# A change to a kernel

A Trainium2 kernel in Tile. Each change is traced through the code before it is run; then its result is given, and at the end why.

## The inputs

From the reference program:

~~~python
D_MODEL = 1024
BATCH = 1
SEQ = 2048
DEPTH = 1
D_MIX = D_MODEL
D_GLA = D_MIX // 2
D_MLA = D_MIX - D_GLA
GLA_HEADS = 4
GLA_DV = D_GLA // GLA_HEADS
GLA_DK = GLA_DV // 2
GLA_QK = GLA_HEADS * GLA_DK
GLA_GATE_RANK = 16
GLA_TAU = 16.0
GLA_CHUNK = 64
MLA_HEADS = 4
MLA_DV = D_MLA // MLA_HEADS
MLA_D_NOPE = 128
MLA_D_ROPE = 64
MLA_Q_RANK = 256
MLA_KV_RANK = 128
ROPE_THETA = 10000.0
Q_BLOCK = 128
RMS_EPS = 1e-6
LN_EPS = 1e-5
DEEPNORM_ALPHA = (2.0 * DEPTH) ** 0.25
DEEPNORM_BETA = (8.0 * DEPTH) ** -0.25
IN_SPLITS = (GLA_QK, GLA_QK, D_GLA, D_GLA, GLA_GATE_RANK, GLA_GATE_RANK,
             MLA_Q_RANK, MLA_KV_RANK, MLA_D_ROPE, D_MLA)
IN_COLS = sum(IN_SPLITS)
kernel_name = "hymba_gla_mla_deepnorm_encoder"
~~~

The reference program's inputs, by name, type and shape:

~~~text
x: float32 [1, 2048, 1024]
positions: int32 [1, 2048]
w_in: float32 [1, 1024, 2528]
gla_wg2_fwd: float32 [1, 16, 256]
gla_bg_fwd: float32 [1, 256]
gla_wg2_bwd: float32 [1, 16, 256]
gla_bg_bwd: float32 [1, 256]
gla_norm_g: float32 [1, 128]
mla_q_norm_g: float32 [1, 256]
mla_w_uq: float32 [1, 256, 768]
mla_kv_norm_g: float32 [1, 128]
mla_w_ukv: float32 [1, 128, 1024]
w_out: float32 [1, 1024, 1024]
ln_g: float32 [1, 1024]
ln_b: float32 [1, 1024]
~~~

## The kernel

This version passes the check below. Parts that the changes do not touch are left out, as marked.

~~~python
import math
from contextlib import ExitStack, contextmanager
import numpy as np
import concourse.bass as bass
import concourse.tile as tile
from concourse import mybir
F32 = mybir.dt.float32
F32R = mybir.dt.float32r
I32 = mybir.dt.int32
AF = mybir.ActivationFunctionType
ALU = mybir.AluOpType
AX = mybir.AxisListType
PSUM = bass.MemoryType.PSUM
DRAM = bass.MemoryType.DRAM
P = 128
# ... lines 16 to 23 left out
QB = 512
NQB = S // QB
# ... lines 26 to 40 left out
PLACE = dict(
# ... lines 42 to 53 left out
    tot=11.2,
    tsum=12.04,
    rcp=13.55,
    keep=14.21,
    oh=12.34,
    ol=12.99,
    y=16.55,
    yc=16.9,
# ... lines 62 to 304 left out
class K:
    def __init__(self, tc, ins, out):
        self.tc, self.nc, self.ins, self.out = tc, tc.nc, ins, out
    def hi(self, dst, src, eng="act"):
        nc = self.nc
        if eng == "act":
            return nc.scalar.activation(dst, src, AF.Copy).ins
# ... lines 312 to 322 left out
    def in_order(self, last, engines=None):
# ... lines 324 to 326 left out
        n = next(k for k in reversed(range(len(traced))) if traced[k] is end) + 1
# ... lines 328 to 338 left out
    def rsqrt_a(self, pool, u, n, name, ps=None):
        nc = self.nc
        l, t, r = (pool.tile([P, n], F32, tag=f"rs_{i}{n}", name=f"{name}_{i}") for i in "ltr")
        if ps is None:
# ... lines 343 to 379 left out
    def load_x(self, c, name, n=1, parts=1):
        xs = []
        for j in range(n):
            xf = self.xfp.tile([P, NK, P], F32, tag="xf", name=f"{name}f{n * c + j}", bufs=2)
            for k in range(0, NK, NK // parts):
                ks = slice(k, k + NK // parts)
# ... lines 386 to 388 left out
    def split_x(self, pool, xs, c, name, eng="pool", parts=1):
# ... lines 390 to 392 left out
        for j, xf in enumerate(xs):
            for k in range(0, NK, NK // parts):
                ks = slice(k, k + NK // parts)
# ... lines 396 to 398 left out
    def run(self):
        tc, nc, ins = self.tc, self.nc, self.ins
        with ExitStack() as top:
            cp = top.enter_context(tc.tile_pool(name="const", bufs=1))
            self.cp = cp
            dp = top.enter_context(tc.tile_pool(name="scr", bufs=1, space=DRAM))
# ... lines 405 to 408 left out
            self.qa_s = [[dp.tile([P, H, QB], F32, name=f"q{p}_s{b}") for p in "hl"] for b in range(NQB)]
            self.qr_s = [[dp.tile([H, 64, QB], F32, name=f"r{p}_s{b}") for p in "hl"] for b in range(NQB)]
            self.gm_s = [dp.tile([P, H, QB], F32, name=f"gm_s{b}") for b in range(NQB)]
            self.oa_s = [dp.tile([P, H, P], F32, name=f"oa_s{c}") for c in range(NCH)]
            self.rope_s = [dp.tile([P, NCH, n, 32], F32, name=f"rope_s{n}") for n in (1, 2)]
            self.r_s = [dp.tile([1, H, QB], F32, name=f"r_s{b}") for b in range(NQB)]
            self.ob_s = [dp.tile([P, H, QB], F32, name=f"ob_s{b}") for b in range(NQB)]
            ident = cp.tile([P, P], F32, name="ident")
            self.ident = ident
# ... lines 418 to 432 left out
            self.wz = top.enter_context(tc.tile_pool(name="wz", bufs=2 * NK + 1, reuse_waits="tile"))
# ... lines 434 to 450 left out
    def rope_angles(self, pos_i, pos_f, invf, hpi):
        V = self.nc.vector
# ... lines 453 to 464 left out
        m1, rest = _trunc(big, 11)
        m2, rest = _trunc(rest, 11)
        m3, m4 = _trunc(rest, 11)
# ... lines 468 to 473 left out
        p1, rest = _trunc(twopi, 15)
        p2, p3 = _trunc(rest, 15)
# ... lines 476 to 493 left out
    def rope_tables(self, hpi):
        tc, nc, V = self.tc, self.nc, self.nc.vector
        keep = tc.keep_in_program_order
        keep(nc.scalar.activation(self.sin[:, :, 1, :], self.sin[:, :, 1, :], AF.Sin))
        keep(nc.scalar.activation(self.cos, self.cos, AF.Sin, scale=-1.0, bias=hpi))
        keep(nc.scalar.preload_act_table_set(EXP_LN))
# ... lines 500 to 502 left out
    def sweep_a(self):
        tc, nc, ins, cp = self.tc, self.nc, self.ins, self.cp
        with ExitStack() as ctx:
# ... lines 506 to 527 left out
            with tc.tile_pool(name="sta", bufs=1, reuse_waits="tile") as sta:
# ... lines 529 to 533 left out
                for g, (c0, n) in enumerate(A_GROUPS):
# ... lines 535 to 544 left out
                    if g == 0:
                        nc.sync.dma_start(self.ident, ins["ident"])
# ... lines 547 to 560 left out
            for i in range(NCH + 1):
# ... lines 562 to 580 left out
                if prev is not None:
                    steps = {(0, 4): ["qk"], (1, 3): ["kt"], (1, 7): ["intra"], (2, 3): ["state"], (2, 7): ["av"]}
                own = {(1, 2): ["lrT"], (1, 5): ["z"]} if i else {(1, 7): ["lrT"], (2, 1): ["z"]}
                for g, (c0, n) in enumerate(A_GROUPS):
# ... lines 585 to 588 left out
                    for k in range(NK):
                        self.mm3(pt[:, :n], xh[:, k, 0], xl[:, k, 0], W[k][0][:, c0:c0 + n],
                                 W[k][1][:, c0:c0 + n], start=(k == 0), stop=(k == NK - 1))
                        for nm in steps.get((g, k), ()):
                            getattr(self, "ga_" + nm)(prev)
                        for nm in own.get((g, k), ()):
# ... lines 595 to 628 left out
    def gate(self, c, xh, xl, pool, wide=False):
# ... lines 630 to 636 left out
        late = pool is self.wl
        u = self.silu(pool, pg, [P, 512], "ub" if late else "gs", f"{c}")
        (self.nc.gpsimd if late else self.store(c)).dma_start(self.u_s[c], u)
    def store(self, c):
        return self.nc.gpsimd if c in STORE_POOL else self.nc.sync
    def t512(self, d, name, dt=F32, bufs=1):
        return d["g1"].tile([P, H, P], dt, tag=name, name=f"{name}_{d['c']}", bufs=bufs)
    def ga_lrT(self, d):
        nc, c = self.nc, d["c"]
        tp = d["tr"].tile([P, 512], F32, tag="tr", name=f"lrT{c}")
        nc.tensor.transpose(tp[:98, :P], d["lr"].bitcast(F32), self.ident)
        d["lrT"] = d["g1"].tile([98, P], F32R, tag="lrT", name=f"lrTs{c}")
        self.hi(d["lrT"], tp[:98, :P])
    def ga_z(self, d):
        nc, c = self.nc, d["c"]
        V, Ac = nc.vector, nc.scalar
# ... lines 653 to 658 left out
        Ac.activation(za, z3, AF.Abs)
        Ac.activation(za, za, AF.Exp, scale=-1.0)
        Ac.activation(za, za, AF.Ln, bias=1.0)
# ... lines 662 to 675 left out
        Ac.activation(E2, b, AF.Exp, scale=-TAU_INV)
        Ac.activation(b, b, AF.Exp, scale=TAU_INV)
        Ac.activation(self.cw[:, c], cl, AF.Exp, scale=TAU_INV)
        d.update(E1=b, E2=E2)
    def ga_qk(self, d):
        nc, c = self.nc, d["c"]
        V = nc.vector
# ... lines 683 to 685 left out
        for h in range(H):
            nc.tensor.transpose(qT[:, h], d["q2"][:, h].rearrange("p a d -> p (a d)"), self.ident)
        kT = d["tr"].tile([P, H, P], F32, tag="tr", name=f"kT{c}")
        for h in range(H):
            nc.tensor.transpose(kT[:, h], d["k2"][:, h].rearrange("p a d -> p (a d)"), self.ident)
# ... lines 691 to 694 left out
        self.store(c).dma_start(self.qd_s[c], f2(qd))
        for r, j in ((slice(0, 64), 0), (slice(64, 128), 1)):
# ... lines 697 to 703 left out
    def ga_kt(self, d):
        nc, c = self.nc, d["c"]
        kt = d["tr"].tile([P, H, P], F32, tag="tr", name=f"kt{c}")
        for h in range(H):
            nc.tensor.transpose(kt[:, h], d["kd"][:, h], self.ident)
# ... lines 709 to 713 left out
    def ga_intra(self, d):
# ... lines 715 to 719 left out
        nc.scalar.activation(At, Ap[:, :, 1], AF.Copy)
# ... lines 721 to 726 left out
    def ga_av(self, d):
# ... lines 728 to 735 left out
        nc.scalar.activation(oi, Op[:, :, 1], AF.Copy)
        nc.vector.tensor_tensor(oi, Op[:, :, 0], oi, ALU.add)
        self.store(c).dma_start(self.oi_s[c], oi.rearrange("p h t -> p (h t)"))
    def ga_state(self, d):
# ... lines 740 to 748 left out
        nc.scalar.activation(Us, Up[:, :, 1], AF.Copy)
        V.tensor_tensor(Us, Up[:, :, 0], Us, ALU.add)
        lo, up = slice(0, 64), slice(64, 128)
        col = lambda j, r: cw[r, j, :, None].to_broadcast([64, H, P])
        G.tensor_tensor(Us, Us, cw[:, 1, :, None].to_broadcast([P, H, P]), ALU.mult)
        self.store(c).dma_start(self.su_s[c][lo], f2(Us)[lo])
        Sm = self.t512(d, "Sm")
        G.tensor_tensor(Sm[up], Sb[up], col(0, up), ALU.mult)
        self.store(c).dma_start(self.su_s[c][up], f2(Sm)[up])
# ... lines 758 to 786 left out
    def sweep_c(self):
        with ExitStack() as ctx:
# ... lines 789 to 798 left out
            def put(n, st, fn, *a, j=None):
                last = st == len(steps) - 1
                p = PLACE_C[n]
                p = (last and PLACE_C_LAST.get(n)) or (not st and PLACE_C_FIRST.get(n)) or p
                todo.append((st + (p if j is None else p[j]), len(todo), fn, a))
# ... lines 804 to 832 left out
    def su_wS(self):
        nc, gq, wqr = self.nc, self.gq, self.wqr
        nc.scalar.activation(gq, gq, AF.Copy, scale=QK_SCALE)
        for ct in range(2):
            nc.scalar.activation(wqr[:, ct], wqr[:, ct], AF.Copy, scale=gq[:, ct:ct + 1])
# ... lines 838 to 879 left out
    def of_step(self, s):
        return s["st"] // 2, slice((s["st"] % 2) * 256, (s["st"] % 2) * 256 + 256)
# ... lines 882 to 919 left out
    def c_sqm(self, d):
        sq = self.w1.tile([P, 256], F32, tag="sqm", name=f"sqm{d['c']}")
        ss = d["ssm"] = self.sm.tile([P, 2], F32, tag="ssm", name=f"ssm{d['c']}")
        Ac = self.nc.scalar
        Ac.activation(sq, d["pm"][:, 0:256], AF.Square, accum_out=ss[:, 0:1])
        Ac.activation(sq[:, 0:P], d["pm"][:, 256:384], AF.Square, accum_out=ss[:, 1:2])
# ... lines 926 to 933 left out
    def c_cq(self, d):
        d["cq"] = self.w1.tile([P, 256], F32, tag="cq", name=f"cq{d['c']}")
        self.nc.scalar.activation(d["cq"], d["pm"][:, 0:256], AF.Copy, scale=d["rm"][:, 0:1])
    def c_ckv(self, d):
        d["ckv"] = self.w1.tile([P, P], F32, tag="ckv", name=f"ckv{d['c']}")
        self.nc.scalar.activation(d["ckv"], d["pm"][:, 256:384], AF.Copy, scale=d["rm"][:, 1:2])
# ... lines 940 to 953 left out
    def c_tm(self, d):
        tp = d["tm"] = self.tr.tile([P, 4, P], F32, tag="tr", name=f"tm{d['c']}")
        for i, src in enumerate((d["cq"][:, 0:P], d["cq"][:, P:2 * P], d["ckv"],
                                 d["krs"].rearrange("p a d -> p (a d)").bitcast(F32))):
            self.nc.tensor.transpose(tp[:, i], src, self.ident)
# ... lines 959 to 984 left out
    def c_tq(self, d):
        tq = d["tq"] = self.tr.tile([P, 4, P], F32, tag="tr", name=f"tq{d['c']}")
        for pr in range(2):
            self.nc.tensor.transpose(tq[:, pr], d["qr"][:, 2 * pr:2 * pr + 2].rearrange("p h d -> p (h d)"), self.ident)
# ... lines 989 to 1013 left out
    def c_M(self, d):
        cw = self.cw[0:64, d["c"]]
        self.nc.gpsimd.tensor_tensor(d["SU"][0:64], d.get("Sf", self.Sf), cw[:, 0, :, None].to_broadcast([64, H, P]),
# ... lines 1017 to 1038 left out
    def c_ss(self, d):
        V = self.nc.vector
# ... lines 1041 to 1051 left out
    def c_ot(self, d):
        d["ot"] = self.tr.tile([P, H, P], F32, tag="tr", name=f"ot{d['c']}")
        for h in range(H):
            self.nc.tensor.transpose(d["ot"][:, h], d["og"][:, h], self.ident)
    def c_oT(self, d):
        d["oT"] = self.w1.tile([P, H, P], F32, tag="oT", name=f"oT{d['c']}")
        self.nc.scalar.activation(d["oT"], d["ot"], AF.Copy, scale=self.gn_c[:, 0:1])
    def c_soT(self, d):
        self.nc.sync.dma_start(self.oa_s[d["c"]], d["oT"])
    def rope(self, dst, src, c, n):
        V = self.nc.vector
# ... lines 1063 to 1079 left out
    def attention(self):
        tc, nc = self.tc, self.nc
        mm = nc.tensor.matmul
        V, G, Ac = nc.vector, nc.gpsimd, nc.scalar
        NP = NKT // 2
        with ExitStack() as ctx:
            qp = self.wz
            sp = ctx.enter_context(tc.tile_pool(name="sp", bufs=NP + 4, reuse_waits="tile"))
            bp = ctx.enter_context(tc.tile_pool(name="bp", bufs=2, reuse_waits="tile"))
            bank = lambda n, bufs=1: ctx.enter_context(tc.tile_pool(name=n, bufs=bufs, space=PSUM, reuse_waits="tile"))
            pM, pO, pX, pA, pS = bank("pM"), bank("pO"), bank("pX"), bank("pA"), bank("pS", 2)
            blocks = [(h, b) for b in range(NQB) for h in range(H)]
            nb = len(blocks)
            stt = [dict(s=[None] * NP) for _ in blocks]
            def fetch(i):
                h, b = blocks[i]
                q = stt[i]["q"] = []
                for p, src in zip("hl", self.qa_s[b]):
                    q.append(qp.tile([P, QB], F32R, tag="wz", name=f"q{p}{i}"))
                    nc.sync.dma_start(q[-1].bitcast(F32), src[:, h])
                for p, src in zip("hl", self.qr_s[b]):
                    q.append(qp.tile([P, QB], F32R, tag="wz", name=f"r{p}{i}"))
                    for r in (slice(0, 64), slice(64, 128)):
                        nc.sync.dma_start(q[-1][r].bitcast(F32), src[h])
            def scores(i, j):
                d = stt[i]
                qh, ql, rh, rl = d["q"]
                ps = d["ps", j] = pS.tile([P, 2, QB], F32, tag="pS", name=f"pS{i}_{j}")
# ... lines 1108 to 1114 left out
            def copy(i, j):
                d = stt[i]
                d["s"][j] = sp.tile([P, 2, QB], F32, tag="s", name=f"s{i}_{j}")
                Ac.activation(d["s"][j], d["ps", j], AF.Copy)
            def smax(i, j):
                d = stt[i]
                s = d["s"][j]
                ps = d.pop(("ps", j))
                src = s if i == 0 else ps
                if j == 0:
                    d["rm"] = bp.tile([P, QB], F32, tag="rm", name=f"rm{i}", bufs=1)
                    V.tensor_tensor(d["rm"], src[:, 0], s[:, 1], ALU.max)
                else:
                    for e in range(2):
                        V.tensor_tensor(d["rm"], src[:, e], d["rm"], ALU.max)
            def tmax(i):
                d = stt[i]
                d["x"] = pX.tile([P, 4, P], F32, tag="x", name=f"mx{i}")
                for e in range(4):
                    nc.tensor.transpose(d["x"][:, e], d["rm"][:, e * P:(e + 1) * P], self.ident)
            def rmax(i):
                d = stt[i]
                d["mc"] = bp.tile([P, 4], F32, tag="mc", name=f"mc{i}")
                V.tensor_reduce(d["mc"], d["x"], AX.X, ALU.max)
            def bmax(i):
                d = stt[i]
                d["mb"] = pM.tile([P, QB], F32, tag="mb", name=f"mb{i}")
                for e in range(4):
                    nc.tensor.transpose(d["mb"][:, e * P:(e + 1) * P], d["mc"][:, e:e + 1].to_broadcast([P, P]),
                                        self.ident)
            def sub(i, j):
                d = stt[i]
                s = d["s"][j]
                V.tensor_tensor(s, s, d["mb"][:, None, :].to_broadcast([P, 2, QB]), ALU.subtract)
            def exp(i, j):
                s = stt[i]["s"][j]
                Ac.activation(s, s, AF.Exp)
            def phi(i, j):
                d = stt[i]
                d["ph", j] = bp.tile([P, 2, QB], F32R, tag="ph", name=f"ph{i}_{j}", bufs=3)
                self.hi(d["ph", j], d["s"][j])
            def plo(i, j):
                d = stt[i]
                d["pl", j] = bp.tile([P, 2, QB], F32R, tag="pl", name=f"pl{i}_{j}", bufs=3)
                self.lo(d["pl", j], d["s"][j], d["ph", j], "pool")
            def acc0(i):
                d = stt[i]
                d["ap"] = pA.tile([P, QB], F32, tag="ap", name=f"ap{i}")
                Ac.activation(d["ap"], d["s"][SUM_DVE[0]][:, 0], AF.Copy)
            def acc(i, j):
                d = stt[i]
                s = d["s"][j]
                if j in SUM_DVE or i == nb - 1:
                    for e in range(2):
                        if j != SUM_DVE[0] or e:
                            V.tensor_tensor(d["ap"], d["ap"], s[:, e], ALU.add)
                elif j == SUM_POOL[1]:
                    d["as"] = bp.tile([P, 2, QB], F32, tag="acc", name=f"acc{i}", bufs=1)
                    G.tensor_tensor(d["as"], d["s"][SUM_POOL[0]], s, ALU.add)
                else:
                    G.tensor_tensor(d["as"], d["as"], s, ALU.add)
            def pv(i, j):
                d = stt[i]
                if j == 0:
                    d["o"] = pO.tile([P, QB], F32, tag="o", name=f"o{i}")
                ph, pl = d.pop(("ph", j)), d.pop(("pl", j))
                for e in range(2):
                    kt = 2 * j + e
                    self.mm3(d["o"], self.vh[:, kt], self.vl[:, kt], ph[:, e], pl[:, e],
                             start=(kt == 0), stop=(kt == NKT - 1))
            def tot(i):
                d = stt[i]
                if i == nb - 1:
                    d["as"] = bp.tile([P, 2, QB], F32, tag="acc", name=f"acc{i}", bufs=1)
                    V.tensor_copy(d["as"][:, 0], d["ap"])
                    return
                V.tensor_tensor(d["ap"], d["ap"], d["as"][:, 1], ALU.add)
                V.tensor_tensor(d["as"][:, 0], d["ap"], d["as"][:, 0], ALU.add)
            def tsum(i):
                d = stt[i]
                d["x"] = pX.tile([P, 4, P], F32, tag="x", name=f"sx{i}")
                for e in range(4):
                    nc.tensor.transpose(d["x"][:, e], d["as"][:, 0, e * P:(e + 1) * P], self.ident)
            def rcp(i):
                d = stt[i]
                rc = bp.tile([P, 4], F32, tag="rc", name=f"rc{i}")
# ... lines 1201 to 1210 stand in the diff
                self.hi(d["oh"], d["o"])
            def ol(i):
                d = stt[i]
                d["ol"] = bp.tile([P, QB], F32R, tag="ofl", name=f"ofl{i}", bufs=1)
                self.lo(d["ol"], d["o"], d["oh"])
            def y(i):
                h, b = blocks[i]
                d = stt[i]
                d["y"] = pX.tile([P, QB], F32, tag="x", name=f"y{i}")
                hs = slice(h * P, (h + 1) * P)
                self.mm3(d["y"], wv_h[:, hs], wv_l[:, hs], d["oh"], d["ol"])
            def yc(i):
                h, b = blocks[i]
                t = bp.tile([P, QB], F32, tag="ofl", name=f"yc{i}", bufs=1)
                Ac.activation(t, stt[i]["y"], AF.Copy)
                nc.sync.dma_start(self.ob_s[b][:, h], t)
            fetch(0)
            fetch(1)
            wv = bp.tile([P, H * P], F32, tag="ofl", name="wvf", bufs=1)
            nc.sync.dma_start(wv, self.ins["wv"])
            wv_h = bp.tile([P, H * P], F32R, name="wv_h", bufs=1)
            wv_l = bp.tile([P, H * P], F32R, name="wv_l", bufs=1)
            Ac.activation(wv, wv, AF.Copy, scale=self.gkv_c[:, 0:1])
            self.hi(wv_h, wv)
            self.lo(wv_l, wv, wv_h, "pool")
            op = OutProj(self, ctx, qp, bp, sp, pS, pM, pX)
            first = [dict(c=c) for c in range(4)]
            todo = []
            def put(place, fn, *a):
                todo.append((place, len(todo), fn, a))
            def at(f, i, j=None):
                p = PLACE_LAST.get(f, PLACE[f]) if i == nb - 1 else PLACE[f]
                return p[j] if isinstance(p, tuple) else p
            own = (("tot", tot), ("tsum", tsum), ("rcp", rcp), ("keep", keep), ("oh", oh), ("ol", ol), ("y", y), ("yc", yc))
            for i in range(nb):
                for j in range(NP):
                    t = NP * i + j
                    put(t, scores, i, j)
                    for n, f in (("copy", copy), ("max", smax), ("sub", sub), ("exp", exp), ("hi", phi), ("lo", plo),
                                 ("pv", pv), ("acc", acc)):
                        if n != "acc" or j != SUM_POOL[0] or i == nb - 1:
                            put(t + at(n, i, j), f, i, j)
                put(NP * i + at("acc0", i), acc0, i)
                for n, f in (("tmax", tmax), ("rmax", rmax), ("bmax", bmax)) + (own if i < nb - 1 else ()):
                    put(NP * i + NP - 1 + at(n, i), f, i)
                if i + 2 < nb:
                    put(NP * i + 4.05, fetch, i + 2)
            out = PLACE_OUT
            end = NP * nb
            for k in range(NK):
                if k < PRE_W:
                    v = NP * (PRE_BLOCK + k)
                    hi, lo = v + out["pre_hi"], v + out["pre_lo"]
                else:
                    hi = end + out["w_hi"] + (k - PRE_W) * out["w_step"]
                    lo = hi + out["w_lo"]
                if k == 0:
                    put(hi - 6, op.fetch_w, k)
                put(hi, op.split_hi, k)
                put(lo, op.split_lo, k)
                if k + 1 < NK:
                    put(lo + 0.01, op.fetch_w, k + 1)
                else:
                    put(max(lo, end + 26) + 0.02, op.load_ln)
                put(end + out["part"][k], lambda k: [op.part(o, k) for o in first[:2]], k)
            for c, o in enumerate(first):
                put(end + (out["lo1"][c - 1] + 0.01 if c else out["hi0"][0] - 6), op.load, o)
                for j in range(2):
                    put(end + out[f"hi{j}"][c], op.hi, o, j)
                    put(end + out[f"lo{j}"][c], op.lo, o, j)
                put(end + out["gate"][c], op.gate, o)
            for c in range(2):
                put(end + out["sum"][c] - 0.01, op.load_res, first[c])
                for n in range(2):
                    put(end + out["sum"][c], op.residual, first[c], n)
                    for k in range(NK):
                        put(end + out["whole"][c] + 0.3 * (NK * n + k), op.part, first[2 + c], k, (n,))
            last = {}
            for _, _, fn, a in sorted(todo, key=lambda e: e[:2]):
                with self.in_order(last):
                    fn(*a)
            late = dict(last)
            fixed = lambda: self.in_order(late, LATE_ORDER)
            rest = {c: o for c, o in enumerate(first)}
            def load(c):
                if c < NCH:
                    rest[c] = dict(c=c)
                    op.load(rest[c])
            def split(c):
                if c < NCH:
                    op.hi(rest[c], 0)
                    op.lo(rest[c], 0)
                    op.gate(rest[c])
                    op.hi(rest[c], 1)
                    op.lo(rest[c], 1)
            with fixed():
                load(4)
# ... lines 1308 to 1334 stand in the diff
        self.single = (pa, "mb"), (pb, "x")
        self.sm = ctx.enter_context(kern.tc.tile_pool(name="smo", bufs=2, reuse_waits="tile"))
        self.raw, self.W, self.gr = {}, {}, {}
    def slot(self, name, dt=F32):
        return self.sp.tile([P, 2, 512], dt, tag="s", name=name)
    def fetch_w(self, k):
        self.raw[k] = self.k.wof.tile([P, D], F32, tag="raw", name=f"wof{k}", bufs=1)
        self.nc.sync.dma_start(self.raw[k], self.k.ins["wO"][k])
    def w_tile(self, p, k):
        if k < PRE_W:
            return self.k.wof.tile([P, D], F32R, tag=f"w{p}", name=f"wo{p}{k}")
        return self.slot(f"wo{p}{k}", F32R).rearrange("p a d -> p (a d)")
    def split_hi(self, k):
        wh = self.w_tile("h", k)
        self.k.hi(wh, self.raw[k])
        self.W[k] = wh,
    def split_lo(self, k):
        wh, = self.W[k]
        wl = self.w_tile("l", k)
        self.k.lo(wl, self.raw[k], wh, "pool")
        self.W[k] = wh, wl
    def load_ln(self):
        self.ln = [self.slot(n) for n in ("lng", "lnb")]
        for t, n in zip(self.ln, ("ln_g", "ln_b")):
            self.nc.sync.dma_start(t, self.k.ins[n].rearrange("p (a d) -> p a d", a=2))
    def load(self, o):
        kern, nc, c = self.k, self.nc, o["c"]
        b, cs = c // 4, slice((c % 4) * P, (c % 4 + 1) * P)
        of = o["of"] = kern.xfp.tile([P, 2, 4, P], F32, tag="xf", name=f"of{c}")
        if c < 4:
            gr = kern.xfp.tile([P, 2, 4, P], F32, tag="xf", name=f"gr{c}")
        else:
            gr = self.gr[c % 2] = self.gr.get(c % 2) or self.slot(f"gr{c}").rearrange("p a (b d) -> p a b d", b=4)
        o["gr"] = gr
        nc.sync.dma_start(of[:, 0], kern.oa_s[c])
        nc.sync.dma_start(gr[:, 0], kern.gm_s[b][:, :, cs])
        nc.sync.dma_start(gr[:, 1], kern.r_s[b][:, :, cs].to_broadcast([P, 4, P]))
        nc.sync.dma_start(of[:, 1], kern.ob_s[b][:, :, cs])
        o["oh"], o["ol"] = [], []
    def gate(self, o):
        of, gr = o["of"], o["gr"]
        for n in range(2):
            self.nc.gpsimd.tensor_tensor(of[:, 1], of[:, 1], gr[:, n], ALU.mult)
    def hi(self, o, j):
        o["oh"].append(self.qp.tile([P, 4, P], F32R, tag="wz", name=f"oh{o['c']}_{j}"))
        self.k.hi(o["oh"][j], o["of"][:, j])
    def lo(self, o, j):
        o["ol"].append(self.qp.tile([P, 4, P], F32R, tag="wz", name=f"ol{o['c']}_{j}"))
        self.k.lo(o["ol"][j], o["of"][:, j], o["oh"][j], "pool")
    def load_res(self, o):
        c = o["c"]
        o["xr"] = self.bp.tile([P, 2, 512], F32, tag="pl", name=f"xr{c}", bufs=3)
        self.nc.sync.dma_start(o["xr"], self.k.ins["x"][c * P:(c + 1) * P].rearrange("p (a d) -> p a d", a=2))
    def banks(self, o):
        c = o["c"]
        if c < 2 or c % 2:
            ps = self.ps.tile([P, 2, 512], F32, tag="pS", name=f"po{c}")
            return [ps[:, 0], ps[:, 1]]
        return [p.tile([P, 512], F32, tag=t, name=f"p{t}{c}") for p, t in self.single]
    def part(self, o, k, ns=(0, 1)):
        wh, wl = self.W[k]
        if "ps" not in o:
            o["ps"] = self.banks(o)
        for n in ns:
            self.k.mm3(o["ps"][n], o["oh"][k // 4][:, k % 4], o["ol"][k // 4][:, k % 4], wh[:, n * 512:(n + 1) * 512],
                       wl[:, n * 512:(n + 1) * 512], start=(k == 0), stop=(k == NK - 1))
    def product(self, o):
        for n in range(2):
            for k in range(NK):
                self.part(o, k, (n,))
            if o["c"] % 2 == 0:
                self.residual(o, n)
        if o["c"] % 2:
            self.residual(o, 0)
            self.residual(o, 1)
    def residual(self, o, n):
        nc, c = self.nc, o["c"]
        if n == 0:
            o["rr"] = self.bp.tile([P, 2, 512], F32, tag="ph", name=f"rr{c}", bufs=3)
            o["bn"] = self.sm.tile([P, 2, 6], F32, tag="bn", name=f"bn{c}")
        rr = o["rr"][:, n]
        nc.vector.scalar_tensor_tensor(rr, o["xr"][:, n], ALPHA, o["ps"][n], ALU.mult, ALU.add)
        nc.vector.bn_stats(o["bn"][:, n], rr)
    def finish(self, o):
        kern, nc, sm = self.k, self.nc, self.sm
        V, Ac = nc.vector, nc.scalar
        c, rr = o["c"], o["rr"]
# ... lines 1422 to 1425 left out
        for n in range(2):
            V.scalar_tensor_tensor(rr[:, n], rr[:, n], mv[:, 0:1], self.ln[0][:, n], ALU.subtract, ALU.mult)
        rs = kern.rsqrt(sm, u, 1, f"ln{c}")
        for n in range(2):
            V.scalar_tensor_tensor(rr[:, n], rr[:, n], rs, self.ln[1][:, n], ALU.mult, ALU.add)
            nc.sync.dma_start(kern.out[c * P:(c + 1) * P, n * 512:(n + 1) * 512], rr[:, n])
def layouts(inputs):
# ... lines 1433 to 1436 left out
    q, k, v, gate, lrf, lrb, cq, ckv, kr, mg = (slice(cols[i], cols[i + 1]) for i in range(10))
# ... lines 1438 to 1468 left out
    a["ident"] = np.eye(P, dtype=np.float32)
# ... lines 1470 to 1491 left out
~~~

## The check

Each version is built for the chip and then run in the instruction-level simulator with its race detector on. The run must end, and the outputs must be finite and agree with the reference within bounds. A version can fail by a data race, a semaphore race, a deadlock, NaN or inf, wrong values, a read of memory that it has not written, or a refusal by the build. The simulator fills memory that was never written with NaN and refuses most reads of bytes that still belong to an earlier tile. Tile gives a tile its slot at its first write; tiles of one tag take their slots in the order in which the code first writes them, while other ready work may be reordered; a deadlock over slots is found when the kernel is built. The race detector takes semaphore waits and drains, with what follows from them, as order. Queue order serves between TensorE's matmuls and transposes, except in the row-tile case below; on another engine it does not order a compute instruction's write after an earlier compute instruction's read, whatever the distance. It also counts as data races, when nothing orders them, two engines on one PSUM bank and 32-partition quadrant, reads included; two matmuls from different row tiles of one tiling mode into one bank and quadrant; and two Pool instructions in which different Q7 cores both read or both write the same 16 partitions, the cores being counted from each operand's start partition. A wait on an engine's compute instruction covers its earlier compute instructions. Most reads of SBUF or PSUM bytes last written under another tensor's name are refused, padding included.

## Change 1, to the kernel above

~~~diff
--- before.py
+++ after.py
@@ -1201,10 +1201,17 @@
                 V.tensor_reduce(rc, d["x"], AX.X, ALU.add)
                 V.reciprocal(rc, rc)
                 d["rc"] = rc
-            def keep(i, e=None):
+            def keep(i):
                 h, b = blocks[i]
-                es = slice(0, 4) if e is None else slice(e, e + 1)
-                Ac.dma_start(self.r_s[b][:, h].rearrange("o (e p) -> p (o e)", p=P)[:, es], stt[i]["rc"][:, es])
+                Ac.dma_start(self.r_s[b][:, h].rearrange("o (e p) -> p (o e)", p=P), stt[i]["rc"])
+            def turn(i):
+                d = stt[i]
+                nc.tensor.transpose(d["x"][0:4, 0], d["rc"], self.ident)
+                d["rr"] = bp.tile([4, P], F32, tag="ofl", name=f"rr{i}", bufs=1)
+                Ac.activation(d["rr"], d["x"][0:4, 0], AF.Copy)
+            def store(i):
+                h, b = blocks[i]
+                nc.sync.dma_start(self.r_s[b][:, h].rearrange("o (e p) -> (o e) p", p=P), stt[i]["rr"])
             def oh(i):
                 d = stt[i]
                 d["oh"] = bp.tile([P, QB], F32R, tag="ofh", name=f"ofh{i}", bufs=1)
@@ -1308,27 +1315,26 @@
                 for c in (2, 3):
                     op.load_res(rest[c])
                 load(5)
+                split(4)
+                load(6)
+                op.load_res(rest[4])
                 for c in (0, 1):
                     op.finish(rest[c])
-                split(4)
-                op.load_res(rest[4])
                 for c in (2, 3):
                     op.residual(rest[c], 0)
                     op.residual(rest[c], 1)
                     op.finish(rest[c])
             for c in range(4, NCH):
                 with fixed():
-                    load(c + 2)
                     split(c + 1)
+                    load(c + 3)
                     if c + 1 < NCH:
                         op.load_res(rest[c + 1])
                     op.product(rest[c])
                     op.finish(rest[c])
                 with self.after(*last.values()), fixed():
-                    for f in {4: (tot, oh, ol), 5: (tsum, rcp), 7: (y, yc)}.get(c, ()):
+                    for f in {4: (tot, oh, ol), 5: (tsum, rcp), 6: (turn, store), 7: (y, yc)}.get(c, ()):
                         f(nb - 1)
-                    if 6 <= c < 10:
-                        keep(nb - 1, c - 6)
 class OutProj:
     def __init__(self, kern, ctx, qp, bp, sp, ps, pa, pb):
         self.k, self.nc, self.qp, self.bp, self.sp, self.ps = kern, kern.nc, qp, bp, sp, ps
~~~

### Trace

1. The diff, hunk by hunk.
 - `keep(i)` loses its `e` argument and stores all of `rc` ([128, 4]) to `r_s` in one DMA from the ScalarE queue.
 - `turn(i)` is new. A TensorE transpose goes from `d["rc"]` into `d["x"][0:4, 0]` (PSUM pool `pX`, tag `x`), then a ScalarE copy goes into `d["rr"]`, [4, 128], pool `bp`, tag `ofl`, `bufs=1`.
 - `store(i)` is new: a DMA on the sync queue from `rr` to `r_s`.
 - In the first `fixed()` block, `split(4)`, `load(6)` and `op.load_res(rest[4])` now come before `finish` of chunks 0 and 1.
 - In the loop, `load(c + 2)` before `split(c + 1)` becomes `split(c + 1)` followed by `load(c + 3)`.
 - The tail of the last block now runs tot, oh, ol at c=4; tsum, rcp at 5; turn, store at 6; y, yc at 7. The four quarter `keep` calls at c=6..9 are gone.

2. `keep` for blocks 0 to 14. `put(..., f, i)` passes only `i`, so the new signature fits. The source `rc` is [128, 4], and the view of `r_s[b][:, h]` (from [1, 512]) is [128, 4] with partition p taking element e*128+p. This is the same set of elements that the former default slice gave. No further use of `e` is printed, since the quarter calls were removed.

3. Operands of `turn`. The transpose input is [128, 4] fp32, the identity is [128, 128], and the output is [4, 128] fp32 in PSUM partitions 0–3. ScalarE may read PSUM and write SBUF. Who wrote `d["rc"]`? `rcp(nb - 1)` did at c=5, by `V.reciprocal(rc, rc)`, before any read here. `d["x"]` at that point is the tile `sx15` made by `tsum`. The operands are legal. The store views 512 values as [4, 128], row e holding e*128+p, which matches the transposed `rc`.

4. Is `bp` large enough for `rr`? A tag shares slots sized to its largest tile; `ofl` already holds 512 fp32 per partition (`ol`, `yc`, `wvf`), and `rr` uses 128. Space does not grow.

5. Moved loads. With NCH=16 the loop covers c=4..15.
 - First trip: before the loop, chunks 4 and 5 are loaded, `split(4)` reads `of4` and `gr4`, then `load(6)` refills `gr[0]` through `self.gr[c % 2]`. `gate(4)` inside `split(4)` has already been traced as the reader of `gr4`, so the refill is a tracked write after read.
 - c=4: `split(5)`, then `load(7)` into `gr[1]`, after `gate(5)`. c=9: `split(10)`, then `load(12)`. c=13 calls `load(16)`, which `if c < NCH` stops.
 - Does `load(12)` at c=9 read `r_s[3]` or `ob_s[3]` too early? The stores of block 15 (h=3, b=3) are traced at c=6 and c=7, before it. The order holds.
 - `of6` needs an `xf` slot. The default count of that pool is in left-out lines; `of4` has had its last reader traced by then, so the new order asks for no more live chunks than before.

6. Other tags of the moved lines. `xr` uses tag `pl`, 3 slots: `xr4` needs `xr1` released, and its readers (`residual` of first[1]) stand in the earlier `todo` list. `oh4`/`ol4` take `wz` slots (17): chunks 0–3 use 16, and the `part` calls of chunks 0 and 1 are already traced. `rr` in tag `ph` keeps its order: `rr3` needs `finish(0)`, which precedes it. These close.

7. Does the one-slot `ofl` tag survive the new tile? For i=15, `ol(15)` at c=4 first writes `ofl15`. `y(15)` at c=7 reads it in `self.mm3(d["y"], wv_h[:, hs], wv_l[:, hs], d["oh"], d["ol"])`. Between them, `turn(15)` at c=6 first writes `rr15` in the same tag with `bufs=1`. First writes in code order are `ofl15`, `rr15`, `yc15`. The copy `Ac.activation(d["rr"], ...)` can therefore start only when `ofl15` is released, and that release depends on all of its readers, the matmuls of `y(15)` at c=7 included. The question becomes whether `y(15)` can run before the copy.

8. What `y(15)` needs: `d["y"] = pX.tile(... tag="x")`, and `pX` has one buffer. Tag `x` over these trips: at c=4 `banks` gives `px4` (c even, not below 2, so `self.single`); at c=5 `tsum` gives `sx15`; at c=6 `product` gives `px6`; at c=7 `y15`. c=5 and c=7 products use `pS`.
 `px6`, and after it `y15`, need `sx15` released. Its accessors are the `tsum` transposes, the `rcp` reduce, and now the `turn` transpose and the copy that reads `d["x"][0:4, 0]`.

9. The cycle is closed: copy into `rr15` → waits for the release of `ofl15` → waits for the `y(15)` matmuls → wait for the `x` slot, behind `px6` and `sx15` → release of `sx15` waits for the copy into `rr15`. No order of the queues breaks it, because both tags have one slot and the first writes come in code order.

10. A second look at `x` alone. `op.product(rest[6])` stands before `turn` in the same trip, so `px6` is first written in code ahead of the late `turn` transpose into `sx15`. `px6` must wait for an access traced after it. If `fixed()` holds TensorE to code order (`LATE_ORDER` and the body of `in_order` are left out), this is already a cycle on that queue: the transpose stands behind a matmul that waits for it. Step 9 does not need that assumption.

11. Was the removed form free of this? The quarter `keep` calls read only `rc`, which has its own tag; `sx15` ended at `rcp` (c=5), and `ofl` passed straight from `ol15` to `yc15` after `y15`. `yc` reads `y15` and writes `ofl` only after the `y15` matmuls, so no loop existed there.

12. Weighing: shapes, arithmetic and moved loads hold up as printed. The slot cycle of step 9 is certain on every schedule and is met while slots are allotted, before any simulated value or race can be seen. The forecast is a deadlock found at the build.

Verdict before the run: it deadlocks (chance of passing: 3 in 100).

### Result

The version deadlocked.

~~~text
DeadlockException: Deadlock detected!
Tile px6_12914 (needed by I-12943, InstMatmult from kernel.py::336) is waiting for a slot of tag 'x' of pool 'pX' (bufs=1); all of that tag's slots are held by sx15_12888.
If the tiles on a line above must be live at the same time, raise bufs= for their tag or give some of them another tag.
  line 1495, in kernel: build(nc, arrays)
  line 1488, in build: with tile.TileContext(nc) as tc:
~~~

## Trying a fix

Step 10 found it: `px6`, needed by I-12943, waits for `sx15`, the holder of tag `x`, which `turn` still uses at c=6. `turn` moves ahead of `product(rest[6])`; and as step 9's `ofl` cycle would survive that, `rr` takes another tag.

~~~diff
--- before.py
+++ after.py
@@ -1208,5 +1208,5 @@
                 d = stt[i]
                 nc.tensor.transpose(d["x"][0:4, 0], d["rc"], self.ident)
-                d["rr"] = bp.tile([4, P], F32, tag="ofl", name=f"rr{i}", bufs=1)
+                d["rr"] = bp.tile([4, P], F32, tag="rm", name=f"rr{i}", bufs=1)
                 Ac.activation(d["rr"], d["x"][0:4, 0], AF.Copy)
             def store(i):
@@ -1334,5 +1334,5 @@
                     op.finish(rest[c])
                 with self.after(*last.values()), fixed():
-                    for f in {4: (tot, oh, ol), 5: (tsum, rcp), 6: (turn, store), 7: (y, yc)}.get(c, ()):
+                    for f in {4: (tot, oh, ol), 5: (tsum, rcp, turn), 6: (store,), 7: (y, yc)}.get(c, ()):
                         f(nb - 1)
 class OutProj:
~~~

All uses of `sx15` now precede `px6`, and `rr15` waits only for `rm15`, last read by `tmax(15)`. Tag `rm` already holds 512 fp32 per partition, so space stays equal. The c=5 product uses `pS`, so `turn` needs nothing from c=6. The main risks are the bodies of `after` and `in_order`, the `xf` slots under the moved loads, and the four-row transpose or its store. A pass is likely. Chance of passing: 84 in 100.

The patched version passed the check.

The pass confirms that moving `turn` to c=5 and `rr` to tag `rm` together cure the fault; the patched version was not run on a chip. Neither edit was tested alone. The store through a TensorE transpose stays. Given up is the trip between `rcp` and `turn`: if `fixed()` holds TensorE to code order, the transpose waits for the reciprocal with `product(rest[6])` behind it.

## Why change 1 failed

By Tile's slot rule, a one-slot tag passes on only after every access to its present tile, and first writes keep code order. So no access to a tile may depend on the tag's next tile, whether directly, through another tag's slot, or through a queue that is held to code order. Before the change the last access to the `x` tile was the reduce in `rcp`, a trip before `product(rest[6])`, and `ofl` had no tile between `ol` and `yc`.

On a chip. The build stops while the instructions are being ordered, so no program exists and nothing reaches a chip.

The trace in hindsight. The forecast was right. Steps 8 to 10 decided it and hold. Step 9 follows from the printed lines alone; step 10 rested on the left-out `in_order` and `LATE_ORDER`, and said so. The message names a tile waiting on `x` and none waiting on `ofl`. The patched version has neither cycle. Its pass also settles for the check the moved loads and tags of steps 5 and 6, the `xf` slots included, and the [4, 128] store view of step 3.

To carry over. When a change adds a later read or write of an existing tile in a one-slot tag, find the tag's next tile, whether it is first written earlier or later in the code than the new access. The new access must not depend on that next tile: follow its operands, the slot that its own output must wait for, and any order held on its queue. With n slots, the same holds for the n-th next tile of the tag if the n - 1 tiles between are still held as well.
